# Column-split tail of the last FFN-down token block: partial accumulation and a two-piece norm

A Trainium2 kernel in Tile, reviewed for correctness before it was run.

## The reference

~~~python
import jax, jax.numpy as jnp
from jax import lax
import numpy as np
D_MODEL = 1024
BATCH = 1
SEQ = 512
DEPTH = 1
GLA_HEADS = 4
GLA_DK_HEAD = 64
GLA_DV_HEAD = 128
GLA_DK = GLA_HEADS * GLA_DK_HEAD
GLA_DV = GLA_HEADS * GLA_DV_HEAD
GLA_GATE_RANK = 16
GLA_GATE_TAU = 16.0
GLA_CHUNK = 64
SWA_Q_HEADS = 8
SWA_KV_HEADS = 2
SWA_HEAD_DIM = 64
SWA_WINDOW = 128
SWA_BLOCK = 128
SWA_Q_DIM = SWA_Q_HEADS * SWA_HEAD_DIM
SWA_KV_DIM = SWA_KV_HEADS * SWA_HEAD_DIM
POOL_GROUPS = 4
POOL_GROUP_DIM = 128
POOL_DIM = POOL_GROUPS * POOL_GROUP_DIM
POOL_WINDOWS = (2, 4, 8, 16)
N_BRANCHES = 3
D_FF = 2816
CONV_WIDTH = 3
RMS_EPS = 1e-6
SPLIT_SIZES = (GLA_DK, GLA_DK, GLA_DV, GLA_GATE_RANK, GLA_DV,
               SWA_Q_DIM, SWA_KV_DIM, SWA_KV_DIM,
               POOL_DIM,
               N_BRANCHES * D_MODEL)
N_IN = sum(SPLIT_SIZES)
SPLIT_POINTS = tuple(int(v) for v in np.cumsum(SPLIT_SIZES)[:-1])
kernel_name = "hybrid_gla_swa_pool_gated_convffn"
def rmsnorm(x, gain):
    xf = x.astype(jnp.float32)
    var = jnp.mean(xf * xf, axis=-1, keepdims=True)
    return (xf * lax.rsqrt(var + RMS_EPS) * gain.astype(jnp.float32)).astype(x.dtype)
def gla_mixer(q, k, v, gate_low, r, w_gate_up, b_gate, norm_gain):
    f32 = jnp.float32
    B, T, _ = q.shape
    nc = T // GLA_CHUNK
    logit = gate_low.astype(f32) @ w_gate_up.astype(f32) + b_gate.astype(f32)
    log_alpha = jax.nn.log_sigmoid(logit) / GLA_GATE_TAU
    def to_chunks(t, d):
        return t.astype(f32).reshape(B, nc, GLA_CHUNK, GLA_HEADS, d).transpose(1, 0, 3, 2, 4)
    qc = to_chunks(q, GLA_DK_HEAD) * (GLA_DK_HEAD ** -0.5)
    kc = to_chunks(k, GLA_DK_HEAD)
    vc = to_chunks(v, GLA_DV_HEAD)
    gc = to_chunks(log_alpha, GLA_DK_HEAD)
    causal = jnp.tril(jnp.ones((GLA_CHUNK, GLA_CHUNK), dtype=bool))
    def step(S, inp):
        qi, ki, vi, gi = inp
        b = jnp.cumsum(gi, axis=2)
        diff = b[:, :, :, None, :] - b[:, :, None, :, :]
        decay = jnp.exp(jnp.where(causal[None, None, :, :, None], diff, -jnp.inf))
        attn = jnp.einsum('bhid,bhjd,bhijd->bhij', qi, ki, decay)
        o = jnp.einsum('bhij,bhjv->bhiv', attn, vi) \
            + jnp.einsum('bhid,bhdv->bhiv', qi * jnp.exp(b), S)
        b_last = b[:, :, -1:, :]
        S_new = jnp.exp(b_last[:, :, 0, :])[..., None] * S \
            + jnp.einsum('bhjd,bhjv->bhdv', ki * jnp.exp(b_last - b), vi)
        return S_new, o
    S0 = jnp.zeros((B, GLA_HEADS, GLA_DK_HEAD, GLA_DV_HEAD), f32)
    _, o = lax.scan(step, S0, (qc, kc, vc, gc))
    o = o.transpose(1, 0, 3, 2, 4).reshape(B, T, GLA_HEADS, GLA_DV_HEAD)
    var = jnp.mean(o * o, axis=-1, keepdims=True)
    o = o * lax.rsqrt(var + RMS_EPS) * norm_gain.astype(f32).reshape(GLA_HEADS, GLA_DV_HEAD)
    o = o.reshape(B, T, GLA_DV) * jax.nn.silu(r.astype(f32))
    return o.astype(q.dtype)
def swa_mixer(q, k, v, sinks):
    f32 = jnp.float32
    B, T, _ = q.shape
    nb = T // SWA_BLOCK
    G = SWA_Q_HEADS // SWA_KV_HEADS
    qb = q.astype(f32).reshape(B, nb, SWA_BLOCK, SWA_KV_HEADS, G, SWA_HEAD_DIM) * (SWA_HEAD_DIM ** -0.5)
    kb = k.astype(f32).reshape(B, nb, SWA_BLOCK, SWA_KV_HEADS, SWA_HEAD_DIM)
    vb = v.astype(f32).reshape(B, nb, SWA_BLOCK, SWA_KV_HEADS, SWA_HEAD_DIM)
    def with_prev(t):
        prev = jnp.concatenate([jnp.zeros_like(t[:, :1]), t[:, :-1]], axis=1)
        return jnp.concatenate([prev, t], axis=2)
    kw, vw = with_prev(kb), with_prev(vb)
    s = jnp.einsum('bnqhgd,bnkhd->bnhgqk', qb, kw)
    blk = jnp.arange(nb)[:, None, None] * SWA_BLOCK
    q_pos = blk + jnp.arange(SWA_BLOCK)[None, :, None]
    k_pos = blk - SWA_BLOCK + jnp.arange(2 * SWA_BLOCK)[None, None, :]
    valid = (k_pos <= q_pos) & (q_pos - k_pos < SWA_WINDOW) & (k_pos >= 0)
    s = jnp.where(valid[None, :, None, None], s, -jnp.inf)
    sink = sinks.astype(f32).reshape(1, 1, SWA_KV_HEADS, G, 1, 1)
    m = jnp.maximum(jnp.max(s, axis=-1, keepdims=True), sink)
    p = jnp.exp(s - m)
    denom = jnp.sum(p, axis=-1, keepdims=True) + jnp.exp(sink - m)
    o = jnp.einsum('bnhgqk,bnkhd->bnqhgd', p / denom, vw)
    return o.reshape(B, T, SWA_Q_DIM).astype(q.dtype)
def pool_mixer(u, w_group, scale):
    f32 = jnp.float32
    B, T, _ = u.shape
    uf = u.astype(f32)
    cs = jnp.cumsum(uf, axis=1)
    pos = jnp.arange(1, T + 1, dtype=f32)
    means = []
    for g, w in enumerate(POOL_WINDOWS):
        cg = cs[..., g * POOL_GROUP_DIM:(g + 1) * POOL_GROUP_DIM]
        shifted = jnp.pad(cg, ((0, 0), (w, 0), (0, 0)))[:, :T]
        cnt = jnp.minimum(pos, float(w))
        means.append((cg - shifted) / cnt[None, :, None])
    pooled = jnp.stack(means, axis=2)
    d = pooled - uf.reshape(B, T, POOL_GROUPS, POOL_GROUP_DIM)
    y = jnp.einsum('btgc,gcd->btgd', d, w_group.astype(f32)).reshape(B, T, POOL_DIM)
    return (y * scale.astype(f32)).astype(u.dtype)
def conv_ffn(h, w_up, conv_w, conv_b, w_down):
    T = h.shape[1]
    up = h @ w_up
    padded = jnp.pad(up, ((0, 0), (CONV_WIDTH - 1, 0), (0, 0)))
    conv = conv_b + conv_w[0] * padded[:, 0:T]
    for i in range(1, CONV_WIDTH):
        conv = conv + conv_w[i] * padded[:, i:i + T]
    gate, val = jnp.split(conv, 2, axis=-1)
    return (jax.nn.gelu(gate, approximate=True) * val) @ w_down
def setup_inputs(seed: int = 0) -> dict:
    key = jax.random.key(seed)
    ks = jax.random.split(key, 20)
    L = DEPTH
    def nrm(k, shape, scale):
        return jax.random.normal(k, shape, jnp.float32) * scale
    return {
        "x": nrm(ks[0], (BATCH, SEQ, D_MODEL), 1.0),
        "norm_mix_pre": 1.0 + nrm(ks[1], (L, D_MODEL), 0.05),
        "norm_mix_post": 1.0 + nrm(ks[2], (L, D_MODEL), 0.05),
        "norm_ffn_pre": 1.0 + nrm(ks[3], (L, D_MODEL), 0.05),
        "norm_ffn_post": 1.0 + nrm(ks[4], (L, D_MODEL), 0.05),
        "w_in": nrm(ks[5], (L, D_MODEL, N_IN), D_MODEL ** -0.5),
        "gla_w_gate_up": nrm(ks[6], (L, GLA_GATE_RANK, GLA_DK), GLA_GATE_RANK ** -0.5),
        "gla_b_gate": nrm(ks[7], (L, GLA_DK), 0.1),
        "gla_norm": 1.0 + nrm(ks[8], (L, GLA_DV), 0.05),
        "swa_sinks": nrm(ks[9], (L, SWA_Q_HEADS), 0.5),
        "pool_w": nrm(ks[10], (L, POOL_GROUPS, POOL_GROUP_DIM, POOL_GROUP_DIM), POOL_GROUP_DIM ** -0.5),
        "pool_scale": 1.0 + nrm(ks[11], (L, POOL_DIM), 0.05),
        "w_branch_gla": nrm(ks[12], (L, GLA_DV, D_MODEL), GLA_DV ** -0.5),
        "w_branch_swa": nrm(ks[13], (L, SWA_Q_DIM, D_MODEL), SWA_Q_DIM ** -0.5),
        "w_branch_pool": nrm(ks[14], (L, POOL_DIM, D_MODEL), POOL_DIM ** -0.5),
        "w_out": nrm(ks[15], (L, D_MODEL, D_MODEL), D_MODEL ** -0.5),
        "ffn_w_up": nrm(ks[16], (L, D_MODEL, 2 * D_FF), D_MODEL ** -0.5),
        "ffn_conv_w": nrm(ks[17], (L, CONV_WIDTH, 2 * D_FF), CONV_WIDTH ** -0.5),
        "ffn_conv_b": nrm(ks[18], (L, 2 * D_FF), 0.01),
        "ffn_w_down": nrm(ks[19], (L, D_FF, D_MODEL), D_FF ** -0.5),
    }
def reference(x, norm_mix_pre, norm_mix_post, norm_ffn_pre, norm_ffn_post, w_in,
              gla_w_gate_up, gla_b_gate, gla_norm, swa_sinks, pool_w, pool_scale,
              w_branch_gla, w_branch_swa, w_branch_pool, w_out,
              ffn_w_up, ffn_conv_w, ffn_conv_b, ffn_w_down):
    B, T, _ = x.shape
    for l in range(DEPTH):
        h = rmsnorm(x, norm_mix_pre[l])
        proj = h @ w_in[l]
        (g_q, g_k, g_v, g_low, g_r, s_q, s_k, s_v, p_u, gates) = jnp.split(proj, SPLIT_POINTS, axis=-1)
        y_a = gla_mixer(g_q, g_k, g_v, g_low, g_r, gla_w_gate_up[l], gla_b_gate[l], gla_norm[l]) @ w_branch_gla[l]
        y_b = swa_mixer(s_q, s_k, s_v, swa_sinks[l]) @ w_branch_swa[l]
        y_c = pool_mixer(p_u, pool_w[l], pool_scale[l]) @ w_branch_pool[l]
        gate = jax.nn.sigmoid(gates.reshape(B, T, N_BRANCHES, D_MODEL))
        merged = gate[:, :, 0] * y_a + gate[:, :, 1] * y_b + gate[:, :, 2] * y_c
        x = x + rmsnorm(merged @ w_out[l], norm_mix_post[l])
        h = rmsnorm(x, norm_ffn_pre[l])
        f = conv_ffn(h, ffn_w_up[l], ffn_conv_w[l], ffn_conv_b[l], ffn_w_down[l])
        x = x + rmsnorm(f, norm_ffn_post[l])
    return x
_drawn_inputs = setup_inputs
def setup_inputs(seed=0):
    import zlib
    import numpy as np
    out = dict(_drawn_inputs(seed))
    spreads = {}
    factors = {'gla_b_gate': 2.819, 'swa_sinks': 6.667, 'ffn_conv_b': 6.866}
    for name, (base, spread) in spreads.items():
        noise = np.random.default_rng([zlib.crc32(name.encode()), seed]).standard_normal(out[name].shape)
        drawn = base * np.exp(spread * noise) if base else spread * noise
        out[name] = __import__('jax').numpy.asarray(drawn.astype(out[name].dtype))
    for name, factor in factors.items():
        out[name] = (out[name] * factor).astype(out[name].dtype)
    return out
~~~

## The kernel before

This version passed the check below.

Parts that the change does not touch are left out, as marked.

~~~python
from contextlib import ExitStack
import concourse.bass as bass
import concourse.tile as tile
from concourse import mybir
from concourse._compat import with_exitstack
F32 = mybir.dt.float32
F32R = mybir.dt.float32r
I32 = mybir.dt.int32
AF = mybir.ActivationFunctionType
ALU = mybir.AluOpType
AX = mybir.AxisListType
P = 128
T = 512
D = 1024
KC = D // P
NT = T // P
DFF = 2816
NF = DFF // P
EPS = 1e-6
VC = 656
NH = NF // 2
TH = T // 2
SEVEN = (5, 7, 9, 11, 13, 15, 17, 19)
LEVELS = (64, 32, 16, 8, 4, 2, 1)
C_GPRE, C_PSC, C_GN, C_BG, C_CW, C_CB, C_END = 0, 8, 12, 16, 18, 150, 194
WARM = 10
FIRST = 2
AHEAD = 2
GATE_OF = (2, 1, 0)
T_PU, T_SK, T_GQ, T_GK, T_R, T_GATE = 0, 4, 5, 7, 9, 13
# ... lines 31 to 43 left out
def kernel_body(ctx: ExitStack, tc: tile.TileContext, x, xT, w_first, w_tiles, w_v, w_br, w_out, w_up, w_down,
# ... lines 45 to 47 left out
    cp = ctx.enter_context(tc.tile_pool(name="cp", bufs=1))
    wp = ctx.enter_context(tc.tile_pool(name="wp", bufs=1))
    hp = ctx.enter_context(tc.tile_pool(name="hp", bufs=1))
    psm = ctx.enter_context(tc.tile_pool(name="psm", bufs=4, space=bass.MemoryType.PSUM))
    psx = ctx.enter_context(tc.tile_pool(name="psx", bufs=4, space=bass.MemoryType.PSUM))
    def load_raw(src, cols=1024):
        raw = wp.tile([P, 1024], F32, tag="raw", name="raw", bufs=2)
        nc.sync.dma_start(raw[:, :cols], src)
        return raw
    def split(raw, hi, lo, c=slice(0, 1024)):
        nc.scalar.copy(hi[:, c], raw[:, c])
        nc.vector.tensor_sub(lo[:, c], raw[:, c], hi[:, c].bitcast(F32))
    def new_w():
        return (wp.tile([P, 1024], F32R, tag="whi", name="whi", bufs=4),
                wp.tile([P, 1024], F32R, tag="wlo", name="wlo", bufs=4))
    def load_w(src, cols=1024):
        raw = load_raw(src, cols)
        hi, lo = new_w()
# ... lines 66 to 85 left out
    def ride(n=None):
        for _ in range(len(riders) if n is None else min(n, len(riders))):
            riders.pop(0)()
    def mm3(ps, lh, ll, rh, rl, first, last):
        ride(1)
        nc.tensor.matmul(ps, lh, rh, start=first, stop=False)
        nc.tensor.matmul(ps, lh, rl, start=False, stop=False)
        nc.tensor.matmul(ps, ll, rh, start=False, stop=last)
    def rstd_small(pool, ssq, n, inv, tag):
        v = pool.tile([P, n], F32, tag=tag + "v", name=tag + "v")
        nc.vector.tensor_scalar(v, ssq, inv, EPS, op0=ALU.mult, op1=ALU.add)
        s = pool.tile([P, n], F32, tag=tag + "s", name=tag + "s")
        nc.scalar.activation(s, v, AF.Sqrt)
        y = pool.tile([P, n], F32, tag=tag + "y", name=tag + "y")
        nc.vector.reciprocal(y, s)
        a = pool.tile([P, n], F32, tag=tag + "a", name=tag + "a")
# ... lines 102 to 104 left out
        r = pool.tile([P, n], F32, tag=tag + "r", name=tag + "r")
        nc.vector.tensor_mul(r, y, a)
        return r
    def rstd_m2(pool, sst, tag, base=None):
        v = pool.tile([P, 1], F32, tag=tag + "v", name=tag + "v", bufs=2)
        s = pool.tile([P, 1], F32, tag=tag + "s", name=tag + "s", bufs=2)
        nc.scalar.activation(s, sst, AF.Sqrt, bias=eps_t if base is None else base, scale=1.0 / D)
        nc.vector.tensor_scalar(v, sst, 1.0 / D, EPS if base is None else base, op0=ALU.mult, op1=ALU.add)
        y = pool.tile([P, 1], F32, tag=tag + "y", name=tag + "y", bufs=2)
        nc.vector.reciprocal(y, s)
        a = pool.tile([P, 1], F32, tag=tag + "a", name=tag + "a", bufs=2)
        nc.vector.scalar_tensor_tensor(out=a, in0=y, scalar=y, in1=v, op0=ALU.mult, op1=ALU.mult)
        r = pool.tile([P, 1], F32, tag=tag + "r", name=tag + "r", bufs=2)
        nc.vector.scalar_tensor_tensor(out=r, in0=a, scalar=-3.0, in1=y, op0=ALU.add, op1=ALU.mult)
        return r
    def base_of(pool, ssq, tag):
        b = pool.tile([P, 1], F32, tag=tag, name=tag, bufs=2)
        nc.vector.tensor_scalar(b, ssq, 1.0 / D, EPS, op0=ALU.mult, op1=ALU.add)
        return b
    sp = tc.tile_pool(name="sp", bufs=1)
    spp = sp.__enter__()
    xTs = [spp.tile([P, T], F32, tag=f"xT{kc}", name=f"xT{kc}") for kc in range(KC)]
    wfr = [spp.tile([P, T], F32, tag="wfr", name=f"wfr{kc}", bufs=4) for kc in range(4)]
    ident = cp.tile([P, P], F32, tag="ident", name="ident")
    small_sb = cp.tile([P, C_END], F32, tag="small", name="small_sb")
# ... lines 130 to 132 left out
    eps_t = cp.tile([P, 1], F32, tag="eps", name="eps_t")
    nc.gpsimd.memset(eps_t, EPS)
    act0 = cp.tile([P, 1], F32, tag="act0", name="act0")
    cp.tile([P, 8], F32, tag="pad", name="pad")
    nc.scalar.activation(act0, eps_t, AF.Sqrt)
    ones = cp.tile([P, P], F32, tag="ones", name="ones")
    nc.gpsimd.memset(ones, 1.0)
    hh_t = hp.tile([P, KC, T], F32R, tag="hhi", name="h_hi")
    hl_t = hp.tile([P, KC, T], F32R, tag="hlo", name="h_lo")
    rstd_b = cp.tile([P, T], F32, tag="rstdb", name="rstd_b")
    def col(c):
        return small_sb[:, c : c + 1]
    w4h = spp.tile([P, KC, T], F32R, tag="w4h", name="w4_hi")
    w4l = spp.tile([P, KC, T], F32R, tag="w4l", name="w4_lo")
    xs = [spp.tile([P, D], F32, tag=f"x{t}", name=f"x{t}") for t in range(NT)]
    warm = psx.tile([P, T], F32, tag="mx", name="warm")
    for _ in range(WARM):
        nc.tensor.matmul(warm[:, :P], ones, ones, start=True, stop=True)
    def first_load(kc):
        nc.sync.dma_start(xTs[kc], xT[kc])
        if kc >= 4:
            wfr.append(spp.tile([P, T], F32, tag="wfr", name=f"wfr{kc}", bufs=4))
# ... lines 155 to 164 left out
    pq = [psm.tile([P, T], F32, tag="mm", name=f"pq{i}") for i in range(4)]
# ... lines 166 to 178 left out
    ssq = cp.tile([P, NT], F32, tag="ssq0", name="ssq0")
    def token_square(t):
        junk = spp.tile([P, D], F32, tag="junk", name="junk")
        nc.scalar.activation(junk, xs[t], AF.Square, accum_out=ssq[:, t : t + 1])
    def rstd_rows(r):
        pb = psx.tile([P, T], F32, tag="mx", name="pb")
        for t in range(NT):
            dg = spp.tile([P, P], F32, tag="dg", name="dg", bufs=2)
# ... lines 187 to 189 left out
    def proj_tile(i, pool=None):
        hi, lo = weight("t", i)
        ps = (psx.tile([P, T], F32, tag="mx", name=f"pj{i}") if pool is psx else
              psm.tile([P, T], F32, tag="mm", name=f"pj{i}"))
# ... lines 194 to 211 left out
    xp = ctx.enter_context(tc.tile_pool(name="xp", bufs=1))
    acc = xp.tile([P, KC, T], F32, tag="big", name="acc")
    with tc.tile_pool(name="mp", bufs=1) as mp:
        mp.tile([P, 8], F32, tag="pad", name="pad")
        sel = mp.tile([P, P], I32, tag="sel", name="sel")
        nc.gpsimd.dma_start(sel, sel_in)
        tri = mp.tile([P, 2, P], F32, tag="tri", name="tri")
        nc.gpsimd.dma_start(tri, tri_in)
        neg = mp.tile([P, 2], F32, tag="neg", name="neg")
        nc.gpsimd.memset(neg, -3e38)
        lvl_mask = mp.tile([P, len(LEVELS) * 64], I32, tag="lvlmask", name="lvl_mask")
        nc.gpsimd.dma_start(lvl_mask, lvl_mask_in)
        scan_mask = mp.tile([P, T], F32, tag="scanmask", name="scan_mask")
        nc.gpsimd.dma_start(scan_mask, scan_mask_in)
        pool_rc = mp.tile([P, 64], F32, tag="poolrc", name="pool_rc")
        nc.gpsimd.dma_start(pool_rc, pool_rc_in)
        hsel = mp.tile([P, 2], F32, tag="hsel", name="hsel")
# ... lines 229 to 231 left out
        wgu_sb = mp.tile([16, 256], F32, tag="wgu", name="wgu_sb")
        nc.gpsimd.dma_start(wgu_sb, wgu)
        sink = mp.tile([P, 8], F32, tag="sink", name="sink")
        nc.gpsimd.dma_start(sink, sinks.partition_broadcast(P))
        nsink = mp.tile([P, 8], F32, tag="nsink", name="nsink")
        gnh = mp.tile([P, 4], F32, tag="gnh", name="gnh")
        nc.vector.tensor_scalar(gnh, small_sb[:, C_GN : C_GN + 4], 0.5, None, op0=ALU.mult)
        T8, T4, T2 = 4, 8, 5
        def t8(shape, name, dt=F32):
            return mp.tile(shape, dt, tag="t8", name=name, bufs=T8)
        def t4(shape, name, dt=F32):
            return mp.tile(shape, dt, tag="t4", name=name, bufs=T4)
        def t2(shape, name, dt=F32):
            return mp.tile(shape, dt, tag="t2", name=name, bufs=T2)
        def new_y(name):
            return (mp.tile([P, 4, T], F32R, tag="yhi", name=name + "_hi"),
                    mp.tile([P, 4, T], F32R, tag="ylo", name=name + "_lo"))
        ybr = {}
        def pool_group(g):
# ... lines 251 to 253 left out
            u = mp.tile([P, 16 + T], F32, tag="pu", name=f"u{g}", bufs=3)
# ... lines 255 to 258 left out
            while sh < w:
                nxt = mp.tile([P, 16 + T], F32, tag="pu", name=f"s{g}_{sh}", bufs=3)
# ... lines 261 to 266 left out
            e = mp.tile([P, 16], F32, tag="pe", name="pe", bufs=2)
            nc.vector.tensor_mul(e, cur[:, 16:32], pool_rc[:, g * 16 : (g + 1) * 16])
            nc.vector.tensor_sub(d[:, :16], e, u[:, 16:32])
        def pool_finish():
# ... lines 271 to 273 left out
            for g in range(4):
                py = psx.tile([P, T], F32, tag="mx", name=f"py{g}")
# ... lines 276 to 299 left out
        vv = mp.tile([P, NT, VC], F32, tag="vv", name="vv")
        for half in range(2):
            pv = [psm.tile([P, T], F32, tag="mm", name=f"pv{half}_{t}") for t in range(NT)]
# ... lines 303 to 315 left out
        V_LOW, V_SV = 512, 528
        def swa_steps():
# ... lines 318 to 320 left out
            def swa_a(b):
# ... lines 322 to 324 left out
                for hh in range(2):
                    for i2 in range(2):
                        sc = psx.tile([P, 2, 2, P], F32, tag="mx", name=f"sc{b}_{hh}_{i2}")
# ... lines 328 to 340 left out
                mx = mp.tile([P, 8], F32, tag="mxs", name="mxs", bufs=2)
                nc.vector.tensor_reduce(out=mx, in_=s, op=ALU.max, axis=AX.X)
                nm = mp.tile([P, 8], F32, tag="nm", name="nm", bufs=2)
                nc.vector.scalar_tensor_tensor(out=nm, in0=mx, scalar=-1.0, in1=nsink, op0=ALU.mult, op1=ALU.min)
                es = mp.tile([P, 8], F32, tag="es", name="es", bufs=2)
                nc.vector.tensor_add(es, sink, nm)
                nc.scalar.activation(es, es, AF.Exp)
                den = mp.tile([P, 8], F32, tag="den", name="den", bufs=2)
# ... lines 349 to 351 left out
                rd = mp.tile([P, 8], F32, tag="rd", name="rd", bufs=2)
# ... lines 353 to 357 left out
            def swa_t(b):
                s = blk.pop(b)
                for hh in range(2):
                    pt = turned[b, hh] = psx.tile([P, 4, P], F32, tag="mx", name=f"pt{b}_{hh}")
                    for i in range(4):
                        riders.append(lambda pt=pt, i=i, hh=hh: nc.tensor.transpose(pt[:, i, :], s[:, hh * 4 + i, :], ident))
            def swa_b(b):
# ... lines 365 to 377 left out
                po = psx.tile([P, 4, P], F32, tag="mx", name=f"po{b}")
# ... lines 379 to 384 left out
                nc.scalar.copy(yh[:, :, bs], po)
                nc.vector.tensor_sub(yl[:, :, bs], po, yh[:, :, bs].bitcast(F32))
            swa_a(0)
            yield
# ... lines 389 to 405 left out
        def r_unit(h):
# ... lines 407 to 410 left out
            nc.scalar.activation(th, r, AF.Tanh, scale=0.5)
            nc.vector.scalar_tensor_tensor(out=sr[:, h, :], in0=th, scalar=1.0, in1=r, op0=ALU.add, op1=ALU.mult)
        def gla_decay():
            pg = psx.tile([P, T], F32, tag="mx", name="pg")
# ... lines 415 to 419 left out
            nc.gpsimd.memset(gl.bitcast(F32), 0.0)
            for dst, src, rh in ((w4, wgu_sb, (0, 32)), (gl, pg[:16, :], (0, 64))):
                rl = tuple(r for r in (0, 32, 64, 96) if r not in rh)
                for r in rh:
                    nc.scalar.copy(dst[r : r + 16, :], src)
                for r in rl:
                    nc.vector.tensor_sub(dst[r : r + 16, :], src, dst[:16, :].bitcast(F32))
            xg = t4([P, 2, T], "xg")
            for p in range(2):
                pl = psx.tile([P, T], F32, tag="mx", name=f"pl{p}")
# ... lines 430 to 437 left out
            for p in range(2):
                nc.vector.tensor_tensor_scan(b[:, p, :], scan_mask, xg[:, p, :], 0.0, op0=ALU.mult, op1=ALU.add)
            return b
        def gla_steps():
            qk = t4([P, 2, T], "qk")
            nc.vector.tensor_mul(qk, gq, gk)
            pd = psx.tile([P, T], F32, tag="mx", name="pdg")
# ... lines 445 to 455 left out
            dg = mp.tile([P, 16], F32, tag="dgl", name="dgl")
# ... lines 457 to 472 left out
            def lvl_prep(li, s):
# ... lines 474 to 486 left out
                for e in range(2):
                    r = slice(e * 64, e * 64 + 64)
                    ev = dd[r].rearrange("p (c n two s) -> p c n two s", c=8, two=2, s=s)
                    qv = qf[r].rearrange("p (c n two s) -> p c n two s", c=8, two=2, s=s)
                    nc.vector.tensor_mul(xqj[r, :, e, :].rearrange("p c (n s) -> p c n s", s=s),
                                         ev[:, :, :, 1, :], qv[:, :, :, 1, :])
            def lvl_mm(li, s):
                xkj, xqj = xk[li % 2], xq[li % 2]
                mk = lvl_mask[:, li * 64 : (li + 1) * 64].rearrange("p (n s) -> p n s", s=s)
                for c2 in range(2):
                    pa = psx.tile([P, 8, 64], F32, tag="mx", name=f"pa{s}_{c2}")
# ... lines 498 to 515 left out
            nc.vector.tensor_mul(qe, e0, gq)
            lvl_mm(len(LEVELS) - 1, LEVELS[-1])
            bl = mp.tile([P, 2, 4], F32, tag="bl", name="bl")
            nc.vector.tensor_copy(bl, e0.rearrange("p a (c t) -> p a c t", t=P)[:, :, :, P - 1])
# ... lines 520 to 528 left out
            ss = mp.tile([P, 16], F32, tag="ss", name="ss")
# ... lines 530 to 535 left out
            for c in range(4):
                cs = slice(c * P, (c + 1) * P)
                S = S2[(c + 1) % 2]
                po = psx.tile([P, 4, P], F32, tag="mx", name=f"go{c}")
                for h in range(4):
                    nc.tensor.matmul(po[:, h, :], at[:, c, h, :], vv[:, c, h * P : (h + 1) * P], start=h == 0, stop=c == 0,
                                     skip_group_check=True)
                if c > 0:
                    for p in range(2):
                        nc.tensor.matmul(po[:, 2 * p : 2 * p + 2, :], qe[:, p, cs], S[:, p, :, :], start=False, stop=True,
                                         skip_group_check=True)
                nc.scalar.copy(o[:, c, :, :], po)
                if c < 3:
                    pk = psx.tile([P, 2, P], F32, tag="mx", name=f"pk{c}")
# ... lines 550 to 553 left out
                    pu = psx.tile([P, 2, P], F32, tag="mx", name=f"pu{c}")
                    Sn = S2[c % 2]
                    for h in range(4):
                        p, e = h // 2, h % 2
                        r = slice(e * 64, e * 64 + 64)
                        nc.tensor.matmul(pu[r, p, :], kt[:, p, r], vv[:, c, h * P : (h + 1) * P], start=True, stop=True)
                    for h in range(4):
                        p, e = h // 2, h % 2
                        r = slice(e * 64, e * 64 + 64)
                        if c == 0:
                            nc.vector.tensor_copy(Sn[r, p, e, :], pu[r, p, :])
                        else:
                            nc.vector.scalar_tensor_tensor(out=Sn[r, p, e, :], in0=S[r, p, e, :],
                                                           scalar=bl[r, p, c : c + 1], in1=pu[r, p, :],
                                                           op0=ALU.mult, op1=ALU.add)
                sqj = t2([P, 4, P], "sqj")
                for h in range(4):
# ... lines 571 to 577 left out
            got = [psx.tile([P, T], F32, tag="mx", name=f"got{h}") for h in range(4)]
# ... lines 579 to 604 left out
        def branch_unit(br, m):
# ... lines 606 to 610 left out
            py = psm.tile([P, T], F32, tag="mm", name=f"py{br}_{m}")
            for j in range(4):
                c = slice(j * 256 + (m % 2) * P, j * 256 + (m % 2) * P + P)
                mm3(py, bh[:, c], blw[:, c], yh[:, j, :], yl[:, j, :], j == 0, j == 3)
            if first_branch[0] == br:
                nc.vector.scalar_tensor_tensor(out=acc[:, m, :], in0=g1, scalar=1.0, in1=py, op0=ALU.add, op1=ALU.mult)
                return
            nc.vector.scalar_tensor_tensor(out=g1, in0=g1, scalar=1.0, in1=py, op0=ALU.add, op1=ALU.mult)
            nc.vector.tensor_add(acc[:, m, :], acc[:, m, :], g1)
            if br == 2:
# ... lines 621 to 626 left out
        def interleave(units, gen, per):
            n = 0
            alive = True
            for i, u in enumerate(units):
                u()
                while alive and n < (i + 1) * per:
                    ride()
                    alive = next(gen, "end") != "end"
# ... lines 635 to 652 left out
        x1 = xp.tile([P, NT, D], F32, tag="big", name="x1")
        h2h = hp.tile([P, KC, T], F32R, tag="hhi", name="h2_hi")
        h2l = hp.tile([P, KC, T], F32R, tag="hlo", name="h2_lo")
# ... lines 656 to 661 left out
        pz = [[psm.tile([P, T], F32, tag="mm", name=f"pz{t}_{n}") if t < 2 else
               psx.tile([P, T], F32, tag="mx", name=f"pz{t}_{n}") for n in range(2)] for t in range(NT)]
        def z_mm(t, kc, wh, wl, ns_=(0, 1)):
            mh, ml = merged[kc // 4]
            tk = slice(t * P, (t + 1) * P)
            for n in ns_:
                ns = slice(n * T, (n + 1) * T)
                nc.tensor.matmul(pz[t][n], mh[:, kc % 4, tk], wh[:, ns], start=kc == 0, stop=False)
                nc.tensor.matmul(pz[t][n], mh[:, kc % 4, tk], wl[:, ns], start=False, stop=False)
                nc.tensor.matmul(pz[t][n], ml[:, kc % 4, tk], wh[:, ns], start=False, stop=kc == KC - 1)
        w45 = (mp.tile([P, 2, D], F32R, tag="yhi", name="wo_hi45"), mp.tile([P, 2, D], F32R, tag="ylo", name="wo_lo45"))
        w6 = mp.tile([P, 2, D], F32R, tag="vv", name="wo6")
        wo = [(w45[0][:, 0, :], w45[1][:, 0, :]), (w45[0][:, 1, :], w45[1][:, 1, :]), (w6[:, 0, :], w6[:, 1, :]),
              (t4([P, D], "wo_hi7", F32R), t4([P, D], "wo_lo7", F32R))]
        for kc in range(4):
            wh, wl = weight("o", kc, ahead=min(AHEAD, 3 - kc))
            split(load_raw(w_out[kc + 4]), *wo[kc])
            for t in range(NT):
                z_mm(t, kc, wh, wl)
        up_first = [weight("u", i) for i in range(2 * FIRST)]
        hns = {}
        warm_s = mp.tile([P, 1], F32, tag="warm_s", name="warm_s")
        nc.scalar.activation(warm_s, acc[:, KC - 1, 0:1], AF.Sqrt, scale=0.0, bias=eps_t)
        def z_token(t, mid=iter(())):
            xr = t4([P, D], f"xr{t}")
            nc.sync.dma_start(xr, x[t])
            ssz = mp.tile([P, 2], F32, tag="ssz", name="ssz", bufs=2)
            for n in range(2):
                for kc in range(4, 8):
                    z_mm(t, kc, *wo[kc - 4], ns_=(n,))
                    for _ in range(2 if n else 0):
                        next(mid, None)
                jk = t2([P, T], "jk")
                nc.scalar.activation(jk, pz[t][n], AF.Square, accum_out=ssz[:, n : n + 1])
                ns = slice(n * T, (n + 1) * T)
                nc.vector.tensor_mul(x1[:, t, ns], pz[t][n], gmp[:, ns])
                if n == 0:
                    zb = base_of(mp, ssz[:, 0:1], "zb")
            for _ in mid:
                pass
            rz = rstd_m2(mp, ssz[:, 1:2], "rz", zb)
            nc.vector.scalar_tensor_tensor(out=x1[:, t, :], in0=x1[:, t, :], scalar=rz, in1=xr, op0=ALU.mult, op1=ALU.add)
        def h_token(t):
            hn = hns[t] = t4([P, D], f"hn{t}")
            ss1 = mp.tile([P, 1], F32, tag="ss1", name="ss1", bufs=2)
            nc.scalar.activation(hn, x1[:, t, :], AF.Square, accum_out=ss1)
            rx = rstd_m2(mp, ss1, "rx")
            nc.vector.scalar_tensor_tensor(out=hn, in0=x1[:, t, :], scalar=rx, in1=gfp, op0=ALU.mult, op1=ALU.mult)
        def h2_token(t):
            hn = hns[t]
            tk = slice(t * P, (t + 1) * P)
            for n in range(2):
                ph = pz[t][n].rearrange("p (k q) -> p k q", q=P)
# ... lines 715 to 721 left out
        def up_mm(ps, w, ts_, mid=iter(())):
            hi, lo = w
            for kc in range(KC):
                c = slice(kc * P, (kc + 1) * P)
                mm3(ps[:, ts_], hi[:, c], lo[:, c], h2h[:, kc, ts_], h2l[:, kc, ts_], kc == 0, kc == KC - 1)
                next(mid, None)
            for _ in mid:
# ... lines 729 to 737 left out
        pf = [psm.tile([P, T], F32, tag="mm", name=f"up{i}") for i in range(2 * FIRST)]
        for i in range(2 * FIRST):
            up_mm(pf[i], up_first[i], slice(0, 256), h2_token(i) if i in (2, 3) else iter(()))
    with tc.tile_pool(name="fp", bufs=1) as fp:
        act = fp.tile([P, 5, NH, TH], F32, tag="act", name="act")
        wt = [new_w() for _ in range(4)]
        slot = {"n": 0}
        def slots(n):
            if n == 2 and slot["n"] % 2:
                slot["n"] += 1
            i = slot["n"] % 8
            slot["n"] += n
            c = slice(i % 2 * T, (i % 2 + n) * T)
            return wt[i // 2][0][:, c], wt[i // 2][1][:, c]
        def f4(name, tag):
            return fp.tile([P, 1024], F32, tag=tag, name=name)
        ys = [fp.tile([P, 2, 4, TH], F32R, tag=f"ys{i}", name=f"ys{i}") for i in range(4)]
# ... lines 755 to 780 left out
        def conv(ps, i):
            t0 = fp.tile([P, T], F32, tag="t0", name="t0", bufs=3)
            nc.scalar.activation(t0, ps, AF.Identity, bias=col(C_CB + i), scale=col(C_CW + 2 * 44 + i))
            nc.vector.scalar_tensor_tensor(out=t0[:, 1:], in0=ps[:, : T - 1], scalar=col(C_CW + 44 + i), in1=t0[:, 1:],
                                           op0=ALU.mult, op1=ALU.add)
            nc.vector.scalar_tensor_tensor(out=t0[:, 2:], in0=ps[:, : T - 2], scalar=col(C_CW + i), in1=t0[:, 2:],
                                           op0=ALU.mult, op1=ALU.add)
            return t0
        def up_finish(n, pg, pv):
            i = n // 2
# ... lines 791 to 801 left out
        for n in range(FIRST, NF):
            if n in SEVEN:
                items += [("s", n, "b11"), ("s", n, "b21"), ("s", n, "p3"), ("t", 2 * n + 2), ("s", n, "p2"),
                          ("s", n, "p1"), ("s", n, "p4"), ("s", n, "b22"), ("t", 2 * n + 3)]
            elif n - 1 not in SEVEN:
                items += [("t", 2 * n), ("t", 2 * n + 1)]
        got_w = {}
        qt = {}
        done = {"i": 0, "taken": 0}
        def s_load(n):
# ... lines 812 to 815 left out
            for q in ("p1", "p2", "p3"):
                qt[q] = fp.tile([P, T], F32, tag=q, name=f"{q}_{n}")
            nc.gpsimd.tensor_add(qt["p3"], b[:, :T], b[:, T:])
            nc.gpsimd.tensor_add(qt["p2"], a[:, :T], qt["p3"])
            nc.gpsimd.tensor_add(qt["p1"], a[:, :T], b[:, :T])
        def half(src):
            hi, lo = slots(1)
            nc.scalar.copy(hi, src)
            nc.vector.tensor_sub(lo, src, hi.bitcast(F32))
            return hi, lo
        def prep(item):
            if item[0] == "t":
                hi, lo = slots(2)
                raw = load_raw(w_up[item[1]])
                nc.scalar.copy(hi, raw)
                nc.vector.tensor_sub(lo, raw, hi.bitcast(F32))
                return hi, lo
            n, q = item[1:]
            a, b = qt["sra"], qt["srb"]
# ... lines 835 to 846 left out
        def fill():
            while done["i"] < len(items):
                it = items[done["i"]]
                size = 2 if it[0] == "t" else 1
                at = slot["n"] + (size == 2 and slot["n"] % 2)
                if at + size - min(place.values(), default=at) > 8 or (it[0] == "s" and not qt):
                    break
                place[it] = at
# ... lines 855 to 861 left out
        def free(*item):
            del place[item]
        steps = ((act[:, 4], (1, 1), True), (act[:, 0], (0, 0), False), (act[:, 1], (0, 1), True),
                 (act[:, 0], (1, 1), True), (act[:, 3], (1, 0), True), (act[:, 1], (1, 1), False),
                 (act[:, 2], (1, 0), False))
        pairs = tuple((k, min(k + 2, NH)) for k in range(0, NH, 2))
        groups = tuple((k, min(k + 4, NH)) for k in range(0, NH, 4))
        def chain_load(s, p):
            k = slice(*pairs[p])
            if s == 0:
                nc.sync.dma_start(ch[p][:, : (k.stop - k.start) * T].rearrange("p (k c) -> p k c", c=T),
                                  w_down[0, 1, :, k, :])
            kh, nh = steps[s][1]
            c = ch[p][:, : (k.stop - k.start) * T].rearrange("p (k c) -> p k c", c=T)
            if steps[s][2]:
                nc.gpsimd.dma_start(c, w_down[kh, nh, :, k, :], accum_op=ALU.add)
            else:
                nc.sync.dma_start(c, w_down[kh, nh, :, k, :])
        todo = [(s, p) for s in range(len(steps)) for p in range(len(pairs))]
        ready = {}
        def w_prepare(upto):
            while len(ready) < min(upto, len(todo)):
                s, p = todo[len(ready)]
                k0, k1 = pairs[p]
                hi, lo = slots(2)
                split(ch[p], hi, lo, slice(0, (k1 - k0) * T))
                ready[s, p] = hi, lo
                if s + 1 < len(steps):
                    chain_load(s + 1, p)
        left = {}
        def l_split(s, g):
            k0, k1 = groups[g]
            h, n = len(left) % 2, k1 - k0
            src = steps[s][0][:, k0:k1, :]
            if s == 3:
                nc.vector.tensor_sub(src, src, act[:, 1, k0:k1, :])
            if s == 5:
                nc.vector.tensor_sub(src, act[:, 2, k0:k1, :], act[:, 0, k0:k1, :])
            nc.scalar.copy(lh[h][:, 0, :n, :], src)
            nc.vector.tensor_sub(lh[h][:, 1, :n, :], src, lh[h][:, 0, :n, :].bitcast(F32))
            left[s, g] = h
        lgroups = [(s, g) for s in range(len(steps)) for g in range(len(groups))]
        def l_prepare(upto):
            while len(left) < min(upto, len(lgroups)):
                l_split(*lgroups[len(left)])
        def whole_mm(ps, w, kcs):
            hi, lo = w
            for kc in kcs:
                c = slice(kc * P, (kc + 1) * P)
                mm3(ps, hi[:, c], lo[:, c], h2h[:, kc, :], h2l[:, kc, :], kc == 0, kc == KC - 1)
        def part_mm(ps, w, r, first):
            for kc in range(4):
                c = slice(kc * P, (kc + 1) * P)
                terms = ((w[0], r[0]), (w[0], r[1]), (w[1], r[0]))
                for t, (x, y) in enumerate(terms):
                    nc.tensor.matmul(ps[:, :TH], x[:, c], y[:, kc, :], start=first and kc == 0 and t == 0,
                                     stop=kc == 3 and t == 2, skip_group_check=not first)
        def yq(i):
            return ys[i][:, 0], ys[i][:, 1]
        def up_std(n):
            ps = [psm.tile([P, T], F32, tag="mm", name=f"up{2 * n + e}") for e in range(2)]
# ... lines 923 to 926 left out
        def up_seven(n):
            bx, by, bz = (psx.tile([P, T], F32, tag="mx", name=f"u{i}_{n}") for i in "xyz")
            pn = [psm.tile([P, T], F32, tag="mm", name=f"up{2 * n + 2 + e}") for e in range(2)]
            ua, ub = (fp.tile([P, T], F32, tag="uo", name=f"u{i}_{n}", bufs=2) for i in "ab")
            def keep(name, ps, scale=1.0):
                t = fp.tile([P, TH], F32, tag="cs", name=name, bufs=4)
# ... lines 933 to 944 left out
            whole_mm(pn[0], w, range(0, 2))
            quarter(bx, "p2", yq(1), False)
            nv = keep("nv", bx)
            whole_mm(pn[0], w, range(2, 5))
            quarter(bx, "p1", yq(2), False)
            u = keep("u", bx, -1.0)
            whole_mm(pn[0], w, range(5, 8))
            free("t", 2 * n + 2)
            quarter(by, "p4", hq(1, 1), False)
            nc.vector.tensor_add(ua[:, TH:], by[:, :TH], nv)
            nc.vector.tensor_sub(ub[:, TH:], u, n7)
            quarter(bx, "b22", yq(3), False)
            nc.scalar.activation(ub[:, :TH], bx[:, :TH], AF.Copy, scale=-1.0)
            up_finish(n, ua, ub)
# ... lines 959 to 961 left out
        for i in range(2 * FIRST):
            up_mm(pf[i], up_first[i], slice(256, 512))
        for j in range(FIRST):
            up_finish(j, pf[2 * j], pf[2 * j + 1])
# ... lines 966 to 968 left out
        while n < NF:
            if n in SEVEN:
                up_finish(n + 1, *up_seven(n))
                n += 2
                if n - 2 == SEVEN[-1]:
                    c0 = fp.tile([P, 2, 2 * T], F32, tag="ys0", name="chain01")
                    c1 = fp.tile([P, 2, 2 * T], F32, tag="ys1", name="chain23")
# ... lines 976 to 978 left out
                continue
            pp = up_std(n)
            if n == NF - 1:
                lh = [fp.tile([P, 2, 4, TH], F32R, tag=f"ys{i}", name=f"lhs{i}") for i in (2, 3)]
                l_prepare(2)
                w_prepare(2)
                ch += [wp.tile([P, 2 * T], F32, tag="raw", name=f"chain{p}", bufs=2) for p in (4, 5)]
                for p in (4, 5):
                    chain_load(0, p)
            up_finish(n, *pp)
            for _ in range(3):
                next(yst, None)
            n += 1
        cb = hp.tile([P, 4, 2, T], F32, tag="hlo", name="comb")
        gpost = cb.rearrange("p i b c -> p i (b c)")[:, 3, :]
        nc.gpsimd.dma_start(gpost, g_ffn_post.partition_broadcast(P))
        nc.gpsimd.tensor_scalar(gpost, gpost, -0.5, None, op0=ALU.mult)
        def lhs(s, k, part, tb):
            tk = slice(tb * P, (tb + 1) * P)
            return lh[left[s, k // 4]][:, part, k % 4, tk]
        qp = {}
        def q_mm(s, tb, p):
            if (s, tb) not in qp:
                qp[s, tb] = (qp[1, tb] if s == len(steps) - 1 else
                             psx.tile([P, T], F32, tag="mx", name=f"q{s}_{tb}") if s in (1, 2) else
                             psm.tile([P, T], F32, tag="mm", name=f"q{s}_{tb}"))
            ps = qp[s, tb]
            wh, wl = ready[s, p]
            k0, k1 = pairs[p]
            last = s == len(steps) - 1
            for k in range(k0, k1):
                c = slice((k - k0) * T, (k - k0 + 1) * T)
                hi, lo = lhs(s, k, 0, tb), lhs(s, k, 1, tb)
                nc.tensor.matmul(ps, hi, wh[:, c], start=k == 0 and not last, stop=False, skip_group_check=last)
                nc.tensor.matmul(ps, hi, wl[:, c], start=False, stop=False, skip_group_check=last)
                nc.tensor.matmul(ps, lo, wh[:, c], start=False, stop=k == NH - 1, skip_group_check=last)
        def square(src, ss):
            jk = fp.tile([P, T], F32, tag="t0", name="jkf", bufs=3)
            nc.scalar.activation(jk, src, AF.Square, accum_out=ss)
        ssf = fp.tile([P, NT, 2], F32, tag="ssf", name="ssf")
        def result(t, rf, fg):
            for n in range(2):
                ns = slice(n * T, (n + 1) * T)
                nc.vector.scalar_tensor_tensor(out=x1[:, t, ns], in0=fg[n], scalar=rf, in1=x1[:, t, ns],
                                               op0=ALU.mult, op1=ALU.add)
                nc.sync.dma_start(out[t, :, ns], x1[:, t, ns])
        def lower_token(tb):
            t = tb + 2
            f = [cb[:, 0, tb, :], cb[:, 2, tb, :]]
            for n in range(2):
                square(f[n], ssf[:, t, n : n + 1])
            fb = base_of(fp, ssf[:, t, 0:1], "fb")
            for n in range(2):
                nc.vector.tensor_mul(f[n], f[n], gpost[:, n * T : (n + 1) * T])
            result(t, rstd_m2(fp, ssf[:, t, 1:2], "rf", fb), f)
        def combine(s, tb):
            q = qp[s, tb]
            c0, c1, c2 = (cb[:, i, tb, :] for i in range(3))
            if s == 0:
                nc.scalar.copy(c2, q)
            elif s == 1:
                nc.scalar.copy(c0, q)
            elif s == 3:
                nc.vector.tensor_sub(c0, q, c0)
                nc.vector.tensor_add(c1, qp[2, tb], c0)
                nc.vector.tensor_add(c0, c0, c2)
                nc.vector.tensor_add(c2, c1, c2)
            elif s == 4:
                nc.vector.tensor_sub(c0, q, c0)
                lower_token(tb)
            elif s == 5:
                nc.vector.tensor_add(c1, q, c1)
                square(c1, ssf[:, tb, 0:1])
                nc.vector.tensor_mul(c1, c1, gpost[:, T:])
        def upper_token(tb):
            q = qp[1, tb]
            fb = base_of(fp, ssf[:, tb, 0:1], "fb")
            square(q, ssf[:, tb, 1:2])
            fg = fp.tile([P, T], F32, tag="t0", name="fg", bufs=3)
            nc.vector.tensor_mul(fg, q, gpost[:, :T])
            result(tb, rstd_m2(fp, ssf[:, tb, 1:2], "rf", fb), [fg, cb[:, 1, tb, :]])
        for s in range(len(steps)):
            whole = len(pairs) if s < len(steps) - 1 else 3
            for p in range(whole):
                w_prepare(s * len(pairs) + p + (3 if whole == len(pairs) else 4))
                if p % 2 == 0:
                    l_prepare(s * len(groups) + p // 2 + 2)
                for tb in range(2):
                    q_mm(s, tb, p)
                if p == 0 and s:
                    for tb in range(2):
                        combine(s - 1, tb)
        l_prepare(len(lgroups))
        w_prepare(len(todo))
        for tb in range(2):
            for p in range(3, len(pairs)):
                q_mm(len(steps) - 1, tb, p)
            upper_token(tb)
def _layout(inputs):
    import numpy as np
    g = {k: np.asarray(v) for k, v in inputs.items()}
    f = np.float32
    a = {}
    x = g["x"][0]
    a["x"] = x.reshape(NT, P, D)
    a["xT"] = np.ascontiguousarray(x.T).reshape(KC, P, T)
    w = g["w_in"][0]
    def tile_cols(w, idx):
        return np.ascontiguousarray(w[:, idx].reshape(KC, P, P).transpose(1, 0, 2)).reshape(P, KC * P)
    ar = np.arange
    sq = np.concatenate([1552 + j * 64 + ar(64) for i in range(4) for j in (i, 4 + i)])
    a["w_first"] = w[:, sq].reshape(KC, P, 4 * P)
    tiles = [2320 + i * P + ar(P) for i in range(4)]
    tiles += [2064 + ar(P)]
    tiles += [i * P + ar(P) for i in range(2)]
    tiles += [256 + i * P + ar(P) for i in range(2)]
    tiles += [1040 + i * P + ar(P) for i in range(4)]
    tiles += [2832 + i * P + ar(P) for i in range(24)]
    a["w_tiles"] = np.stack([tile_cols(w, t) for t in tiles])
# ... lines 1098 to 1104 left out
    a["w_out"] = g["w_out"][0].reshape(KC, P, D)
    order = [c for i in range(NH) for j in (i, NH + i) for c in (j, NF + j)]
    a["w_up"] = np.stack([tile_cols(g["ffn_w_up"][0], c * P + ar(P)) for c in order])
    a["w_down"] = g["ffn_w_down"][0].reshape(2, NH, P, 2, T).transpose(0, 3, 2, 1, 4)
    a["pool_w"] = np.ascontiguousarray(g["pool_w"][0].transpose(1, 0, 2))
    a["wgu"] = g["gla_w_gate_up"][0]
# ... lines 1111 to 1140 left out
def kernel(**inputs):
# ... lines 1142 to 1145 left out
    a = _layout(inputs)
    nc = _bacc.Bacc("TRN2", target_bir_lowering=False, num_devices=1)
    arrays, args = {}, []
    for name, v in a.items():
        arrays[f"in_{name}_dram"] = v
        args.append(nc.dram_tensor(f"in_{name}_dram", v.shape, mybir.dt.from_np(v.dtype), kind="ExternalInput").ap())
    args.append(nc.dram_tensor("out_0_dram", (NT, P, D), F32, kind="ExternalOutput").ap())
# ... lines 1153 to 1157 left out
~~~

## The change

The final token block finishes its last accumulation in two halves of 256 columns, so that squaring and gain multiplication of the first half need not be written as one 512-column step after the last matmul. `q_mm` gains a column range, and `upper_last` sums squares per half. The first half's sum is folded into the norm's base through `fc`, so only the second half's sum remains for `rstd_m2`. The goal is a shorter serial tail after the last matmul.

~~~diff
--- before.py
+++ after.py
@@ -996,9 +996,9 @@
         def lhs(s, k, part, tb):
             tk = slice(tb * P, (tb + 1) * P)
             return lh[left[s, k // 4]][:, part, k % 4, tk]
         qp = {}
-        def q_mm(s, tb, p):
+        def q_mm(s, tb, p, part=slice(0, T)):
             if (s, tb) not in qp:
                 qp[s, tb] = (qp[1, tb] if s == len(steps) - 1 else
                              psx.tile([P, T], F32, tag="mx", name=f"q{s}_{tb}") if s in (1, 2) else
                              psm.tile([P, T], F32, tag="mm", name=f"q{s}_{tb}"))
@@ -1006,15 +1006,16 @@
             wh, wl = ready[s, p]
             k0, k1 = pairs[p]
             last = s == len(steps) - 1
             for k in range(k0, k1):
-                c = slice((k - k0) * T, (k - k0 + 1) * T)
+                c = slice((k - k0) * T + part.start, (k - k0) * T + part.stop)
                 hi, lo = lhs(s, k, 0, tb), lhs(s, k, 1, tb)
-                nc.tensor.matmul(ps, hi, wh[:, c], start=k == 0 and not last, stop=False, skip_group_check=last)
-                nc.tensor.matmul(ps, hi, wl[:, c], start=False, stop=False, skip_group_check=last)
-                nc.tensor.matmul(ps, lo, wh[:, c], start=False, stop=k == NH - 1, skip_group_check=last)
+                po = ps[:, part]
+                nc.tensor.matmul(po, hi, wh[:, c], start=k == 0 and not last, stop=False, skip_group_check=last)
+                nc.tensor.matmul(po, hi, wl[:, c], start=False, stop=False, skip_group_check=last)
+                nc.tensor.matmul(po, lo, wh[:, c], start=False, stop=k == NH - 1, skip_group_check=last)
         def square(src, ss):
-            jk = fp.tile([P, T], F32, tag="t0", name="jkf", bufs=3)
+            jk = fp.tile([P, T], F32, tag="t0", name="jkf", bufs=3)[:, : src.shape[-1]]
             nc.scalar.activation(jk, src, AF.Square, accum_out=ss)
         ssf = fp.tile([P, NT, 2], F32, tag="ssf", name="ssf")
         def result(t, rf, fg):
             for n in range(2):
@@ -1049,8 +1050,21 @@
             elif s == 5:
                 nc.vector.tensor_add(c1, q, c1)
                 square(c1, ssf[:, tb, 0:1])
                 nc.vector.tensor_mul(c1, c1, gpost[:, T:])
+        ssl = fp.tile([P, 1], F32, tag="ssl", name="ssl")
+        def upper_last(tb):
+            q = qp[1, tb]
+            fb = base_of(fp, ssf[:, tb, 0:1], "fb")
+            fg = fp.tile([P, T], F32, tag="t0", name="fg", bufs=3)
+            cut = (slice(0, 256), slice(256, 512))
+            square(q[:, cut[0]], ssl)
+            nc.vector.tensor_mul(fg[:, cut[0]], q[:, cut[0]], gpost[:, cut[0]])
+            fc = fp.tile([P, 1], F32, tag="fc", name="fc")
+            nc.vector.scalar_tensor_tensor(out=fc, in0=ssl, scalar=1.0 / D, in1=fb, op0=ALU.mult, op1=ALU.add)
+            square(q[:, cut[1]], ssf[:, tb, 1:2])
+            nc.vector.tensor_mul(fg[:, cut[1]], q[:, cut[1]], gpost[:, cut[1]])
+            result(tb, rstd_m2(fp, ssf[:, tb, 1:2], "rf", fc), [fg, cb[:, 1, tb, :]])
         def upper_token(tb):
             q = qp[1, tb]
             fb = base_of(fp, ssf[:, tb, 0:1], "fb")
             square(q, ssf[:, tb, 1:2])
@@ -1070,11 +1084,18 @@
                         combine(s - 1, tb)
         l_prepare(len(lgroups))
         w_prepare(len(todo))
         for tb in range(2):
-            for p in range(3, len(pairs)):
-                q_mm(len(steps) - 1, tb, p)
-            upper_token(tb)
+            if tb == 0:
+                for p in range(3, len(pairs)):
+                    q_mm(len(steps) - 1, tb, p)
+                upper_token(tb)
+                continue
+            q_mm(len(steps) - 1, tb, 3)
+            for c in (slice(0, 256), slice(256, 512)):
+                for p in range(4, len(pairs)):
+                    q_mm(len(steps) - 1, tb, p, c)
+            upper_last(tb)
 def _layout(inputs):
     import numpy as np
     g = {k: np.asarray(v) for k, v in inputs.items()}
     f = np.float32
~~~

## The check

The check is the build for the chip, then a run in the instruction-level simulator with its race detector on. The run must end, and the outputs must be finite and agree with the reference within bounds. The ways it can end:

A. it passes
B. a data race: two accesses to the same memory (SBUF, PSUM or DRAM) that nothing orders, a PSUM bank conflict among them
C. a semaphore race: a wait that different increments can meet, or an increment or clear that is not ordered with a wait and can change what the wait sees
D. deadlock or hang: instructions wait on each other for ever, whether the build finds the cycle, the simulator stops, or the run times out
E. NaN or inf turns up in an output or on the way
F. wrong values: finite, but they differ from the reference by more than the check allows
G. a read of memory that was never written or still holds another tile's data, or an access out of bounds
H. the build refuses the kernel: no space, an operand or instruction that the hardware rules do not allow, or a check of the builder such as low-precision accumulation
I. the chip stops the program with an error

## The review, before the run

**PSUM accumulation in `qp[1, 1]`.** The last step adds onto the step-1 product with `start=k == 0 and not last`, so no matmul of this step clears the written-bits. Step 1 wrote all 512 columns with a starting matmul at `k == 0`, and nothing else takes that bank: `mx` has four slots and steps 1 and 2 hold two each. The Trainium skill's PSUM page says a matmul without the start flag adds where the bit is set, per column. The 256-column pieces therefore add correctly.

The early `stop` on columns 0:256 (`k == 10`) precedes more matmuls into columns 256:512. Those carry `skip_group_check=last`, and `stop` does not clear bits.

**Coverage of k.** `NH` is 11, so there are six pairs, with `p = 5` being `(10, 11)`. For `tb = 1`, `p = 0..2` run in the main loop, `p = 3` runs whole, and `p = 4, 5` run once per half. Every (k, column) is added exactly once. The slice `(k - k0) * T + part.start` to `(k - k0) * T + part.stop` selects the same columns in `wh` and `wl` as `ps[:, part]`.

**Operands still resident.** Weights rotate over four full buffers. When `w_prepare(len(todo))` has run, they hold `p = 2, 3, 4, 5` of the last step, so a second pass over 4 and 5 reads live data. The left groups alternate two buffers: group 1 (k 4..7) is in `lh[1]` and group 2 (k 8..10) in `lh[0]`. Pairs 3 to 5 need only those groups.

**Bank sharing: the place that deserves the least trust.** ACT and DVE read `q[:, cut[0]]` while PE could still be writing columns 256:512 of the same bank. Disjoint columns do not help on the chip; the skill's PSUM page counts them as a collision. Tile orders accesses within a PSUM tensor by bank, and the second-half matmuls stand earlier in the code. The reads must therefore wait for them. That would remove the hoped-for overlap but keeps the result safe. ACT and DVE reading one bank also occurs in `upper_token`, which already passed.

**Norm arithmetic.** `fb = ssf[:, 1, 0]/D + EPS`, `fc = ssl/D + fb`, and `rstd_m2` adds `ssf[:, 1, 1]/D`. This is the full 1024-column mean plus one EPS. `ssl` is a separate word from `ssf[:, tb, 1:2]`, so neither accumulator output overwrites the other. The factor of -2 from `rstd_m2` still meets the -0.5 in `gpost`. The gain columns `gpost[:, cut[i]]` match `fg`'s columns.

**Slots of `t0` (three).** First writes run jk, fg for token 0, then jk, fg, jk for token 1. The fourth needs only the first junk tile freed. The fifth needs token 0's `fg`, whose last reader is `result(0, ...)`, earlier in the code. No cycle.

**Uninitialised reads.** Both halves of `fg` are written before `result` reads it. The unwritten half of the sliced junk tile is never read. `square`'s `src.shape[-1]` is 512 for old callers and 256 for the new ones, and tiles carry a shape.

**Space.** Two new one-column tags cost a few dozen bytes per partition. Visible tiles in this phase are large: `act` 56,320 bytes, `ys` 32,768, weights and raw 40,960, `hp` 32,768, `big` 16,384. A rough total lies near 212,000 against about 212,992 usable, so room is small but probably enough. Hidden lines prevent an exact count.

**Legality.** 256-column float32r matmuls into half a bank already occur in `up_mm`. `scalar_tensor_tensor` on `[P, 1]` already occurs in `rstd_m2`.

Chances: A 83%, B 6%, C 1%, D 2%, E 1%, F 2%, G 1%, H 3%, I 1%.

Forecast: A

## The result

The version passed the check. It also gave the right result on a Trainium2 chip.

## Which parts matter

Each of these was run through the same check:

- the change without its part at lines 1010 to 1016 (from `c = slice((k - k0) * T, (k - k0 + 1) * T)`) of the kernel before: was refused by the build ("AssertionError: activation free size mismatch: AP[0] has 512 elements per partition, AP[1] has 256 elements per partition /   line 1174, in kernel: kernel_body(tc, *args) /   line 1096, in kernel_body: upper_last(tb)")

## Why

The version passed, and it gave the right result on a Trainium2 chip. The one run with a part left out bears on shapes alone. The rest below is argued from the code.

**Shape agreement in `square`.** The left-out part runs from `c = slice(...)` to the `jk` line. Without it the build refused an activation of 512 elements against 256, inside `upper_last(tb)`. The call is `square(q[:, cut[0]], ssl)`, and the uncut junk tile is 512 wide. The change cuts it with `[:, : src.shape[-1]]`, so both operands are 256 wide, and older callers still get 512. That run stopped at the build, so it says nothing about numbers. By the code, the old `q_mm` body ignores a column range, so pairs 4 and 5 would have been added twice over all columns for token 1 (not run).

**Each product is added once.** `NH` is 11, so there are six pairs. For `tb == 1`, pairs 0 to 2 run in the main loop and pair 3 runs whole. Pairs 4 and 5 run once per half. `ps[:, part]` and the weight slice are offset by the same `part.start` and `part.stop`. An offset on one side only would have mixed columns (not run).

**Accumulation onto step 1.** The last step reuses `qp[1, tb]`, and `start=k == 0 and not last` is false throughout it. The written-bits that step 1 set on all 512 columns therefore stay. A start at `k == 0` of the last step would have cleared the bits of the whole bank, not its data, and that matmul would have overwritten every column's sum instead of adding to it (not run). `stop` on the first half comes before the second half's matmuls, which carry `skip_group_check=last`.

**Operands of the second pass.** Whole-weight tiles rotate over four buffers. At `p == 2` of the last step `w_prepare` already reaches 6 * 6 + 2 + 4 = 42, all of `todo`. Pairs 2 to 5 are then resident and nothing overwrites them. The left groups of the last step are numbers 18, 19 and 20, in `lh[0]`, `lh[1]` and `lh[0]`. Group 2 replaces group 0 only after pairs 0 and 1 have been written out for both tokens.

**Reads of the shared bank.** Both halves of `q` lie in one PSUM tile. All matmuls, second half included, stand in the code before `upper_last(tb)`. The dependency tracking orders accesses in one bank of a tensor, so the squares and multiplies follow the matmuls, and reads by ScalarE and VectorE do not overlap. An order by columns alone would have left a bank collision possible.

**The norm.** `fb` holds the upper columns' mean share plus one `EPS`. `fc` adds `ssl / D`, and `rstd_m2` adds the other quarter's sum. Building `fc` with `base_of` would have lost `fb`. Writing both sums to one word would have lost the first if `fc` were built after the second square; as written, `fc` reads it before (neither run).

**Not settled.** No timing is shown. If the bank order holds as argued, the first half's square cannot start under the second half's matmuls, so any gain must come from elsewhere. The exact SBUF margin is also unknown, beyond the fact that the build found room.

## On a chip

The Trainium skill's PSUM page says that two engines in one bank and quadrant at once raise an error even on disjoint columns, with mostly wrong data for the readers, so the order of the split reads is one thing a chip run tests beyond the values. The result states that this version was right on a Trainium2 chip. How fast it is there rests on nothing shown.

## The review in hindsight

The forecast was right. The deciding step was the one on bank sharing: "the second-half matmuls stand earlier in the code. The reads must therefore wait for them." It put safety in code order and bank tracking rather than in the disjoint columns. The count of pairs and the residency of weights and left groups also hold when worked out with the prepare counts.

One real gap is how lightly it treated the junk tile. It mentioned `src.shape[-1]` only under uninitialised reads, noting that the unwritten half is never read. It did not say that the activation needs equal sizes on both sides. The run with that part left out was refused on exactly this point.

The line "The fifth needs token 0's `fg`" is also firmer than the code supports. By then the junk tile of token 1's first square may be free as well. Either way no cycle follows.

## What to carry to other kernels

When an accumulation is cut into column ranges, count each contraction index once per column, and check that no start flag falls in the bank while any piece there already holds a partial sum and still has matmuls to add, because it clears the bits of the whole bank on the quadrants it writes and the next matmul then overwrites. When a helper begins to receive narrower operands, follow every scratch tile inside it: the run with the narrowing left out was refused for a size mismatch. Disjoint columns of one PSUM bank do not make two engines independent, so look for what orders them.
